# A change to a kernel

A Trainium2 kernel in raw Bass. Each change is traced through the code before it is run; then its result is given, and at the end why.

## The inputs

From the reference program:

~~~python
D_MODEL = 1024
BATCH = 1
SEQ = 2048
DEPTH = 1
DEC_BATCH = 8
DEC_SEQ = 1
PAST_LEN = 16384
PAGE_SIZE = 128
MIX_W = D_MODEL
H_A = D_MODEL // 256
DK = 128
DV = 128
W_A = H_A * DV
QKV_DIM = 2 * H_A * DK + H_A * DV
CONV_W = 4
DN_CHUNK = 64
W_B = MIX_W - W_A
H_B = 4
DH_B = W_B // H_B
GM_CHUNK = 128
D_FF = 4 * D_MODEL
OFF_G = QKV_DIM
OFF_A = OFF_G + W_A
OFF_B = OFF_A + H_A
OFF_U = OFF_B + H_A
OFF_V = OFF_U + W_B
PROJ_DIM = OFF_V + W_B
EPS = 1e-6
kernel_name = "hymba_gdn_gmlp_decode_step"
_drawn_inputs = setup_inputs
def setup_inputs(seed: int = 0) -> dict:
    key = jax.random.key(seed)
    ks = jax.random.split(key, 20)
    f32 = jnp.float32
    def nrm(k, shape, scale):
        return jax.random.normal(k, shape, f32) * scale
    dt = jnp.exp(jax.random.uniform(ks[8], (DEPTH, H_A), f32, math.log(1e-3), math.log(1e-1)))
    return {
        'x_prompt': nrm(ks[0], (BATCH, SEQ, D_MODEL), 1.0),
        'x_sample': nrm(ks[1], (DEC_BATCH, DEC_SEQ, D_MODEL), 1.0),
        'state_delta': nrm(ks[2], (DEPTH, DEC_BATCH, H_A, DK, DV), 0.05),
        'state_conv': nrm(ks[3], (DEPTH, DEC_BATCH, CONV_W - 1, QKV_DIM), 1.0),
        'norm_mix_g': 1.0 + nrm(ks[4], (DEPTH, D_MODEL), 0.05),
        'w_in': nrm(ks[5], (DEPTH, D_MODEL, PROJ_DIM), D_MODEL ** -0.5),
        'conv_w': nrm(ks[6], (DEPTH, CONV_W, QKV_DIM), CONV_W ** -0.5),
        'A_log': jnp.log(jax.random.uniform(ks[7], (DEPTH, H_A), f32, 1.0, 16.0)),
        'dt_bias': dt + jnp.log(-jnp.expm1(-dt)),
        'o_norm_g': 1.0 + nrm(ks[9], (DEPTH, DV), 0.05),
        'v_norm_g': 1.0 + nrm(ks[10], (DEPTH, W_B), 0.05),
        'w_s': nrm(ks[11], (DEPTH, H_B, GM_CHUNK, GM_CHUNK), GM_CHUNK ** -0.5),
        'b_s': 1.0 + nrm(ks[12], (DEPTH, H_B, GM_CHUNK), 0.1),
        'w_o': nrm(ks[13], (DEPTH, MIX_W, D_MODEL), MIX_W ** -0.5),
        'norm_ffn_g': 1.0 + nrm(ks[14], (DEPTH, D_MODEL), 0.05),
        'w_up': nrm(ks[15], (DEPTH, D_MODEL, D_FF), D_MODEL ** -0.5),
        'w_down': nrm(ks[16], (DEPTH, D_FF, D_MODEL), D_FF ** -0.5),
        'norm_f_g': 1.0 + nrm(ks[17], (D_MODEL,), 0.05),
    }
def setup_inputs(seed=0):
    import zlib
    import numpy as np
    out = dict(_drawn_inputs(seed))
    spreads = {}
    factors = {'o_norm_g': 3.177}
    for name, (base, spread) in spreads.items():
        noise = np.random.default_rng([zlib.crc32(name.encode()), seed]).standard_normal(out[name].shape)
        drawn = base * np.exp(spread * noise) if base else spread * noise
        out[name] = __import__('jax').numpy.asarray(drawn.astype(out[name].dtype))
    for name, factor in factors.items():
        out[name] = (out[name] * factor).astype(out[name].dtype)
    return out
~~~

## The kernel

This version passes the check below. Parts that the changes do not touch are left out, as marked.

~~~python
from contextlib import ExitStack
import concourse.bass as bass
from concourse import mybir
F32 = mybir.dt.float32
F32R = mybir.dt.float32r
I32 = mybir.dt.int32
ALU = mybir.AluOpType
ACT = mybir.ActivationFunctionType
AX = mybir.AxisListType
P = 128
D = 1024
KT = D // P
T = 2048
NCH = T // P
NS = 8
# ... lines 16 to 18 left out
HW = H * DK
# ... lines 20 to 24 left out
FF = 4 * D
BLK = 1024
NBT = BLK // P
GH = 2
NG = FF // P // GH
# ... lines 30 to 32 left out
def heads(ap, n=H):
    return ap.rearrange("p (h d) -> p h d", h=n)
# ... lines 35 to 51 left out
def rsqrt(eng, sem, base, r, m, tmp, fused=False):
# ... lines 53 to 76 left out
        last = pe.matmul(out, wh, xh, start=False, stop=stop and k == n - 1, skip_group_check=skip)
    return last
class Stats:
    def __init__(self, c, st, tag, junk):
        self.c, self.junk = c, junk
        self.ss, self.ms, self.rt, self.rs = (st.sb(tag + n, [P, 10]) for n in ("ss", "ms", "rt", "rs"))
        self.squared, self.ms_made, self.refined = c.sem(tag + "squared"), c.sem(tag + "ms_made"), c.sem(tag + "refined")
    def square(self, act, m, col, src, r=P):
        wait(act, self.squared, m)
        act.activation(self.junk[0:r, :], src, ACT.Square, accum_out=self.ss[0:r, col:col + 1]).then_inc(self.squared, 1)
    def scales(self, eng, pair, col, n=2, r=P):
        eng.wait_ge(self.squared, pair * 2 + n)
        cols = slice(col, col + n)
        eng.tensor_scalar(self.ms[0:r, cols], self.ss[0:r, cols], 1.0 / D, EPS, ALU.mult, ALU.add).then_inc(self.ms_made, 1)
        eng.wait_ge(self.ms_made, pair + 1)
        rsqrt(eng, self.refined, pair * RSQRT_STEPS, self.rs[0:r, cols], self.ms[0:r, cols], self.rt[0:r, cols])
    def scaled(self, eng, pair, col, out, src, gain, r=P):
        eng.wait_ge(self.refined, (pair + 1) * RSQRT_STEPS)
        return eng.scalar_tensor_tensor(out=out, in0=src, scalar=self.rs[0:r, col:col + 1], in1=gain[0:r, :],
                                        op0=ALU.mult, op1=ALU.mult)
# ... lines 97 to 99 left out
        self.gain, self.xn, self.hi, self.lo, self.bank, self.two_banks = gain, xn, hi, lo, bank, two_banks
# ... lines 101 to 113 left out
    def cut_hi(self, act, m, k, cols, r=P):
# ... lines 115 to 118 left out
    def cut_lo(self, dve, m, k, cols, r=P):
# ... lines 120 to 125 left out
class Stage:
    def __init__(self, nc, stack):
        self.nc, self.stack = nc, stack
    def sb(self, name, shape, dt=F32):
        return self.stack.enter_context(self.nc.sbuf_tensor(name, shape, dt))
# ... lines 131 to 151 left out
    sb, sem = st.sb, c.sem
# ... lines 153 to 179 left out
HALF = P // 2
# ... lines 181 to 265 left out
class Keys:
    def __init__(self, c, io, room, bank, ga_exp):
        self.c, self.io, self.bank, self.ga_exp = c, io, bank, ga_exp
        tile = lambda n: room[:, n * HW:(n + 1) * HW]
        self.kt, self.em, self.nm = [tile(0), tile(1)], [tile(2), tile(3)], [tile(4), tile(5)]
        self.blk = room[:, 0:HALF * HALF].rearrange("p (i j) -> p i j", j=HALF)
# ... lines 272 to 286 left out
    def store(self, sp, n):
        sp.wait_ge(self.s["n_made"], n + 1)
        nm, stored = heads(self.nm[n % 2]), self.s[f"n_stored{n % 2}"]
# ... lines 290 to 318 left out
    def scale(self, dve, n):
        c, s, nm, bank = self.c, self.s, self.nm[n % 2], self.bank[n % 2]
# ... lines 321 to 338 left out
        for h in range(H):
            ins = dve.scalar_tensor_tensor(out=head(nm, h), in0=head(bank, h), scalar=c.negb[:, n, h:h + 1],
# ... lines 341 to 345 left out
        blk, s = self.blk, self.s
        if j == 1:
            dve.wait_ge(s["blk_loaded"], 16)
        rows, cols = HALF - 1 - j, j
# ... lines 350 to 357 left out
def project(c, io, stack):
    nc, sem, psum = c.nc, c.sem, c.psum
    st = Stage(nc, stack)
    sb = st.sb
# ... lines 362 to 372 left out
    xn = room[:, 0:2 * D].rearrange("p (a d) -> p a d", a=2)
    gain, junk = room[:, 2 * D:3 * D], room[:, 3 * D:4 * D]
# ... lines 375 to 378 left out
    xs_loaded, gain_loaded = sem("xs_loaded"), sem("gain_loaded")
# ... lines 380 to 401 left out
    with nc.Block() as block:
# ... lines 403 to 449 left out
        def split_hi(eng, t):
# ... lines 451 to 453 left out
            eng.activation(w_hi[t % 2][:, :, 0:m], w_raw[:, t % 2, :, 0:m], ACT.Copy).then_inc(whi_made, 1)
# ... lines 455 to 464 left out
        def _(eng):
# ... lines 466 to 483 left out
            for t in range(NT):
# ... lines 485 to 493 left out
                for g, cols, bank in blocks():
                    eng.wait_ge(p_ready, t * NB5 + g + 1)
                    m = min(cols.stop, T) - cols.start
                    if kind == "ab":
                        ins = eng.activation(c.ab[:, cols], bank[0:2 * H, :], ACT.Copy)
                    elif kind == "conv":
                        ins = eng.activation(line[:, 3 + cols.start:3 + cols.start + m], bank[:, 0:m], ACT.Copy)
                    else:
                        ins = eng.activation(y[:, cols.start:cols.start + m], bank[:, 0:m],
                                             ACT.Silu if kind == "gate" else ACT.Copy)
                    if g == NB5 - 1 and kind != "ab":
                        ins = eng.activation(c.p_s[:, f:f + 1, :], bank[:, m:].unsqueeze(1), ACT.Copy)
                    ins.then_inc(bank_free, 1)
# ... lines 507 to 512 left out
        def _(eng):
            def split_lo(t):
                eng.wait_ge(whi_made, t + 1)
                m = width(t)
                eng.tensor_tensor(w_lo[t % 2][:, :, 0:m], w_raw[:, t % 2, :, 0:m], w_hi[t % 2][:, :, 0:m].bitcast(F32),
                                  ALU.subtract).then_inc(wlo_made, 1)
# ... lines 519 to 525 left out
            def convolve(t, f):
# ... lines 527 to 530 left out
                for j in range(1, 4):
                    eng.wait_ge(conv, (t - 1) * 3 + j)
                    ins = eng.scalar_tensor_tensor(out=y[:], in0=line[:, j:j + T], scalar=tap(j), in1=y[:],
                                                   op0=ALU.mult, op1=ALU.add)
                    if j == 3:
                        ins.then_inc(conv_made, 1)
                    else:
                        ins.then_inc(conv, 1)
                eng.tensor_copy(c.tail[:, f:f + 1, :], line[:, T:T + 3].unsqueeze(1)).then_inc(tail_made, 1)
            eng.wait_ge(gain_loaded, 16)
# ... lines 541 to 548 left out
            eng.tensor_copy(c.taps[:], psum[7][:, 0:NCONV * 28].rearrange("p (f r) -> p f r", r=28)).then_inc(taps_made, 1)
# ... lines 550 to 597 left out
def mix_constants(c, io, ws):
    nc, sem, psum = c.nc, c.sem, c.psum
# ... lines 600 to 607 left out
        eng.affine_select(out=ws, in_=ws, compare_op=ALU.is_ge, fill=0.0, base=0,
                          pattern=[[0, H], [-1, P]], channel_multiplier=1).then_inc(masked, 1)
# ... lines 610 to 614 left out
    def dve(eng):
        eng.wait_ge(turned, 1)
        eng.tensor_copy(c.wsT[:], psum[3][:, :]).then_inc(copied, 1)
# ... lines 618 to 620 left out
def mix(c, io, stack):
    nc, sem, psum = c.nc, c.sem, c.psum
    st = Stage(nc, stack)
    sb = st.sb
# ... lines 625 to 633 left out
    junk, junk_q, vt, gt, gb, dif, emQ, eg = (sb(n, [P, HW]) for n in ("junk", "junk_q", "vt", "gt", "gb", "dif", "emQ", "eg"))
# ... lines 635 to 643 left out
    S, ga = c.S, c.ga
# ... lines 645 to 663 left out
    def by_head(pe, bank, lhsT, rhs, opens=True, closes=True, group=False):
# ... lines 665 to 669 left out
        hi, lo, bank, cols = oT_hi[o % 2], oT_lo[o % 2], (bG, bH)[half], slice(half * 512, (half + 1) * 512)
# ... lines 671 to 677 left out
        last = three_pass(pe, bank, [(hi[:, k, :], lo[:, k, :], c.wo_hi[:, k, cols], c.wo_lo[:, k, cols])
                                     for k in (range(H, KT) if part == 0 else range(H))], start=part == 0, stop=part == 1)
        if part == 1:
            last.then_inc(s["wo_ready"], 1)
    def pe_pass(pe, n):
# ... lines 683 to 739 left out
        if F:
# ... lines 741 to 746 left out
            last.then_inc(s["y_ready"], 1)
    def x1_add(dve, o, half):
        cols = slice(half * 512, (half + 1) * 512)
# ... lines 750 to 752 left out
        dve.tensor_tensor(x1[o % 2][:, cols], (bG, bH)[half], xres[o % 2][:, cols], ALU.add).then_inc(s["x1_made"], 1)
    def build_u(dve, f):
# ... lines 755 to 757 left out
        for b in range(2):
# ... lines 759 to 762 left out
            ins = dve.transpose(u[up:up + q32, :, low:low + q32], t[low:low + q32, :, 0:q32])
        ins.then_inc(s["u_turned"], 1)
    def dve_pass(dve, n):
# ... lines 766 to 769 left out
        if L:
            dve.wait_ge(s["p_ready"], q + 1)
            dve.wait_ge(s["av_made"], q + 1)
            for h in range(H):
                ins = dve.scalar_tensor_tensor(out=head(R, h), in0=head(bO, h), scalar=c.negg[:, q, h:h + 1],
                                               in1=head(av, h), op0=ALU.mult, op1=ALU.add)
            ins.then_inc(s["r_made"], 1)
        if O:
            dve.wait_ge(s["oTa_hi"], o + 1)
            dve.tensor_tensor(oT_lo[o % 2][:, 0:H, :], heads(bX), oT_hi[o % 2][:, 0:H, :].bitcast(F32),
                              ALU.subtract).then_inc(s["oTa_lo"], 1)
        if L:
            dve.wait_ge(s["gm_ready"], q + 1)
            wait(dve, s["oTb_lo"], q)
            dve.tensor_tensor(ob[:], bF, c.b_row[:], ALU.add).then_inc(s["ob_sum"], 1)
# ... lines 785 to 793 left out
        if L:
            dve.wait_ge(s["oTb_hi"], q + 1)
            dve.tensor_tensor(oT_lo[q % 2][:, H:KT, :], heads(ob[:]), oT_hi[q % 2][:, H:KT, :].bitcast(F32),
                              ALU.subtract).then_inc(s["oTb_lo"], 1)
            dve.wait_ge(s["sd_ready"], q + 1)
            for h in range(H):
                ins = dve.scalar_tensor_tensor(out=head(S, h), in0=head(S, h), scalar=ga[:, q, 5, h:h + 1], in1=head(bX, h),
                                               op0=ALU.mult, op1=ALU.add)
            ins.then_inc(s["s_updated"], 1)
            dve.wait_ge(s["o_squared"], q + 1)
            dve.wait_ge(s["epsq_made"], q + 1)
            dve.scalar_tensor_tensor(out=ms[:, 0:H], in0=oss[:], scalar=1.0 / DK, in1=epsq[q % 2][:],
                                     op0=ALU.mult, op1=ALU.add).then_inc(s["ms_made"], 1)
        if F:
            dve.wait_ge(s["vb_squared"], f + 1)
            dve.tensor_scalar(ms[:, H:H + 1], ss8[:], 1.0 / HW, EPS, ALU.mult, ALU.add).then_inc(s["ms_made"], 1)
# ... lines 810 to 812 left out
        if L:
            wait(dve, s["oT_ready"], q)
            dve.tensor_tensor(heads(oa[:]), heads(bO), along(rs[:, 0:H]), ALU.mult).then_inc(s["oa_part"], 1)
        if F:
# ... lines 817 to 819 left out
            dve.tensor_tensor(heads(av[:]), heads(vt[:]), along(c.alpha[:, f, :]), ALU.mult).then_inc(s["av_made"], 1)
            dve.wait_ge(s["q_squared"], f + 1)
            dve.tensor_scalar(epsq[f % 2][:], ssq[:], EPS, DK * EPS, ALU.add, ALU.mult).then_inc(s["epsq_made"], 1)
        if F:
# ... lines 824 to 828 left out
            dve.wait_ge(s["y_ready"], f + 1)
            dve.tensor_copy(heads(U[0:HALF, :])[:, :, HALF:P], heads(bY[0:HALF, 0:H * HALF])).then_inc(s["u_final"], 1)
    def act_pass(act, n):
# ... lines 832 to 839 left out
        if O:
            act.wait_ge(s["oT_ready"], o + 1)
            wait(act, s["wo_ready"], 2 * (o - 1))
            act.activation(oT_hi[o % 2][:, 0:H, :], heads(bX), ACT.Copy).then_inc(s["oTa_hi"], 1)
        if F:
            act.wait_ge(s["pt_v"], f + 1)
            wait(act, s["av_made"], f)
            act.activation(vt[:], bD, ACT.Copy).then_inc(s["v_copied"], 1)
            act.wait_ge(s["pt_g"], f + 1)
            wait(act, s["gg_made"], f)
            act.activation(gt[:], bE, ACT.Copy).then_inc(s["g_copied"], 1)
        if L:
            act.wait_ge(s["w_ready"], q + 1)
            wait(act, s["sd_ready"], q)
            act.activation(w[:], bY, ACT.Copy).then_inc(s["w_made"], 1)
            act.wait_ge(s["ob_made"], q + 1)
            wait(act, s["wo_ready"], 2 * (q - 1))
            act.activation(oT_hi[q % 2][:, H:KT, :], heads(ob[:]), ACT.Copy).then_inc(s["oTb_hi"], 1)
            act.wait_ge(s["o_ready"], q + 1)
            for h in range(H):
                ins = act.activation(head(sqo, h), head(bO, h), ACT.Square, accum_out=oss[:, h:h + 1])
            ins.then_inc(s["o_squared"], 1)
        if F:
            act.wait_ge(s["pt_k"], f + 1)
            for h in range(H):
                ins = act.activation(head(kd[f % 2], h), head(bE, h), ACT.Copy, scale=ga[:, f, 4, h:h + 1])
            ins.then_inc(s["kd_made"], 1)
            act.wait_ge(s["pt_b"], f + 1)
            wait(act, s["ms_made"], 2 * f)
            act.activation(junk[:], bF, ACT.Square, accum_out=ss8[:]).then_inc(s["vb_squared"], 1)
            act.wait_ge(s["pt_q"], f + 1)
            wait(act, s["epsq_made"], f)
            for h in range(H):
                ins = act.activation(head(junk_q, h), head(bD, h), ACT.Square, accum_out=ssq[:, h:h + 1])
            ins.then_inc(s["q_squared"], 1)
            act.wait_ge(s["x_ready"], f + 1)
            act.activation(xs[:], bY[0:HALF, 0:H * HALF], ACT.Copy).then_inc(s["xs_made"], 1)
    def pool_pass(pool, n):
# ... lines 878 to 882 left out
        if F:
            pool.wait_ge(s["gb_loaded"], 16 * (f + 1))
            pool.tensor_tensor(heads(dif[:]), heads(gb[:]), along(ga[:, f, 2, :]), ALU.subtract).then_inc(s["dif_made"], 1)
# ... lines 886 to 898 left out
        if F:
            pool.wait_ge(s["g_copied"], f + 1)
            pool.tensor_tensor(heads(gg[f % 2][:]), heads(gt[:]), across(c.o_gain[:]), ALU.mult).then_inc(s["gg_made"], 1)
    def load_raw(sp, f):
        wait(sp, s["u_turned"], f - 1)
        wait(sp, s["y_ready"], f - 1)
        for b in range(2):
            sp.dma_start(heads(T64[f % 2][b * HALF:(b + 1) * HALF, :]), tv[b, f]).then_inc(s["t64_loaded"], 16)
        sp.dma_start(N21[f % 2][HALF:P, :], io["n21_dram"][f]).then_inc(s["n21_loaded"], 16)
        wait(sp, s["qk_ready"], f - 1)
        wait(sp, s["qe_made"], f - 1)
        sp.dma_start(heads(qt[f % 2][:]), raw_tile(f, 0)).then_inc(s["qt_loaded"], 16)
# ... lines 911 to 915 left out
        sp.dma_start(heads(kt[f % 2][:]), raw_tile(f, 1)).then_inc(s["kt_loaded"], 16)
        for tile, group, loaded, turned in ((vraw, 2, "v_loaded", "pt_v"), (graw, 3, "gate_loaded", "pt_g"),
                                            (braw, 5, "vb_loaded", "pt_b")):
            wait(sp, s[turned], f)
            sp.dma_start(heads(tile[:]), raw_tile(f, group)).then_inc(s[loaded], 16)
# ... lines 921 to 923 left out
    def sp_pass(sp, n):
# ... lines 925 to 934 left out
        if n < NCH:
            wait(sp, s["ob_made"], n - 1)
            sp.dma_start(heads(ut[n % 2][:]), raw_tile(n, 4)).then_inc(s["ut_loaded"], 16)
# ... lines 938 to 942 left out
    def cut_w_o_hi(act, k):
        act.wait_ge(wo_loaded[k % 2], 16 * (k // 2) + 16)
        act.activation(c.wo_hi[:, k, :], wo_raw[k % 2], ACT.Copy).then_inc(wo_hi_made, 1)
    def cut_w_o_lo(dve, k):
        dve.wait_ge(wo_hi_made, k + 1)
        dve.tensor_tensor(c.wo_lo[:, k, :], wo_raw[k % 2], c.wo_hi[:, k, :].bitcast(F32), ALU.subtract).then_inc(wo_lo_made, 1)
    with nc.Block() as block:
        @block.sync
        def _(sp):
# ... lines 952 to 958 left out
            sp.dma_start(io["new_delta_prompt"][0, 0].rearrange("h k v -> k h v"), heads(S[:])).then_inc(s["delta_stored"], 16)
# ... lines 960 to 991 left out
def sample(c, io, stack):
    nc, sem, psum = c.nc, c.sem, c.psum
    st = Stage(nc, stack)
    sb = st.sb
    N = NS
# ... lines 997 to 1004 left out
    acc, part = sb("s_acc", [P, NCONV, N]), sb("s_part", [P, NCONV, N])
# ... lines 1006 to 1009 left out
    sq = sb("s_sq", [N, 3 * HW])
# ... lines 1011 to 1022 left out
    bank = [b[0:N, :] for b in psum]
# ... lines 1024 to 1028 left out
    with nc.Block() as block:
        @block.sync
        def _(eng):
# ... lines 1032 to 1038 left out
            eng.dma_start(io["new_conv_sample"][0, :, 0:2, :], io["state_conv"][0, :, 1:3, :]).then_inc(s["stored"], 16)
            eng.wait_ge(s["rows_made"], 6)
            eng.dma_start(io["new_conv_sample"][0, :, 2, :], rows[:]).then_inc(s["stored"], 16)
            eng.dma_start(io["new_conv_prompt"][0, 0], prow[:]).then_inc(s["stored"], 16)
            eng.wait_ge(s["tok_made"], 1)
            eng.dma_start(io["new_gmlp_v_sample"][0, :, 0, :], tok[5][:]).then_inc(s["stored"], 16)
            eng.wait_ge(s["outer_added"], 8)
            eng.dma_start(io["new_delta_sample"][0].rearrange("b h k v -> k (b h) v"), states[:]).then_inc(s["stored"], 16)
            eng.wait_ge(s["stored"], 16 * 5)
        @block.tensor
        def _(pe):
# ... lines 1050 to 1054 left out
            pe.transpose(bank[6][:, 0:8], c.ab[:, T:TW], c.ident[0:8, 0:8]).then_inc(s["ab_turned"], 1)
# ... lines 1056 to 1070 left out
            pe.matmul(psum[3][:, 0:N * H], c.ones[0:N, :], egm[:].rearrange("t b h -> t (b h)"), start=True, stop=True).then_inc(s["eg_ready"], 1)
# ... lines 1072 to 1096 left out
            for half in range(2):
                cols = slice(half * 512, (half + 1) * 512)
                three_pass(pe, y_banks[half], [(oT_hi[:, k, :], oT_lo[:, k, :], c.wo_hi[:, k, cols], c.wo_lo[:, k, cols])
                                               for k in range(KT)]).then_inc(s["y_ready"], 1)
# ... lines 1101 to 1111 left out
        def _(act):
# ... lines 1113 to 1119 left out
            for i, bk in enumerate((0, 1, 5)):
                act.activation(sq[:, i * HW:(i + 1) * HW], bank[bk], ACT.Square).then_inc(s["squared"], 1)
            act.wait_ge(g_made, 1)
            own_a.did(act, act.activation(eg[:], g[:, 0, :], ACT.Exp))
            act.activation(egm[:, 0, :], eg[:], ACT.Copy).then_inc(s["rest_made"], 1)
            act.wait_ge(s["o_summed"], 1)
            act.activation(sq[:, 0:HW], o[:], ACT.Square).then_inc(s["osq"], 1)
            act.wait_ge(s["oT_ready"], 1)
            act.activation(oT_hi[:], psum[7][:, 0:KT * N].rearrange("p (k t) -> p k t", k=KT), ACT.Copy).then_inc(s["oT_hi_made"], 1)
        @block.vector
        def _(dve):
# ... lines 1131 to 1138 left out
            dve.tensor_tensor(acc[:], acc[:], part[:], ALU.add).then_inc(s["acc_made"], 1)
            dve.wait_ge(s["raw_turned"], 1)
            for i in range(3):
                dve.tensor_copy(rows[:, i * 512:(i + 1) * 512], bank[i]).then_inc(s["rows_made"], 1)
                dve.tensor_copy(prow[:, i * 512:(i + 1) * 512], psum[3 + i][0:3, :]).then_inc(s["rows_made"], 1)
# ... lines 1144 to 1150 left out
            dve.tensor_scalar(ms[:, 8:9], ss[:, 8:9], 1.0 / HW, EPS, ALU.mult, ALU.add).then_inc(s["ms_made"], 1)
# ... lines 1152 to 1166 left out
            for h in range(H):
                dve.tensor_tensor(km[:, h], kT[:, h, :].unsqueeze(1).to_broadcast([P, N, N]), c.eye8[:], ALU.mult)
                ins = dve.tensor_tensor(qm[:, h], qT[:, h, :].unsqueeze(1).to_broadcast([P, N, N]), c.eye8[:], ALU.mult)
            ins.then_inc(s["masks_made"], 1)
            dve.wait_ge(s["eg_ready"], 1)
            dve.tensor_copy(egb[:], psum[3][:, 0:N * H].rearrange("p (b h) -> p b h", h=H)).then_inc(s["egb_made"], 1)
# ... lines 1173 to 1185 left out
            dve.tensor_tensor(o[:], o[:], qk_prod[:], ALU.add).then_inc(s["o_summed"], 1)
# ... lines 1187 to 1191 left out
            dve.tensor_scalar(oms[:], oss[:], 1.0 / DK, EPS, ALU.mult, ALU.add).then_inc(s["oms_made"], 1)
# ... lines 1193 to 1196 left out
            def update(u):
# ... lines 1198 to 1201 left out
                dve.tensor_tensor(part_s, outer_banks[u % 4].rearrange("p (b v) -> p b v", b=4), part_s,
                                  ALU.add).then_inc(s["outer_added"], 1)
# ... lines 1204 to 1206 left out
            dve.tensor_tensor(oT_lo[:], psum[7][:, 0:KT * N].rearrange("p (k t) -> p k t", k=KT), oT_hi[:].bitcast(F32),
                              ALU.subtract).then_inc(s["oT_lo_made"], 1)
            for u in range(4):
                update(u)
            for half in range(2):
                cols = slice(half * 512, (half + 1) * 512)
                dve.wait_ge(s["y_ready"], half + 1)
                did(dve.tensor_tensor(c.x_s[:, cols], y_banks[half], c.x_s[:, cols], ALU.add))
            for u in range(4, 8):
                update(u)
def ffn(c, io, stack):
    nc, sem, psum = c.nc, c.sem, c.psum
    st = Stage(nc, stack)
# ... lines 1220 to 1225 stand in the diff
    h_lo = sb("h_lo", [P, KT, W], F32R)
    up_raw = sb("up_raw", [P, 2, KT, P])
    dn_raw = sb("dn_raw", [P, D])
    up_hi = [sb(f"up_hi{i}", [P, KT, P], F32R) for i in range(2)]
# ... lines 1230 to 1237 stand in the diff
    relu = sb("relu", [P, NZ * ZW])
    sqr = sb("sqr", [P, ZW])
# ... lines 1240 to 1246 stand in the diff
    out_made = [sem(f"out_made{b}") for b in range(2)]
    row_scaled = sem("row_scaled")
    stored = [sem(f"stored{i}") for i in range(2)]
# ... lines 1250 to 1255 stand in the diff
    UNITS = (2 * NBT, 2 * NBT + 2)
    def slot(blk, m):
        return acc[:, (blk * NBT + m) % ACCS, :]
    def zblocks(blk, i):
# ... lines 1260 to 1271 stand in the diff
        @block.sync
        def _(eng):
            def load_rows(blk, m):
                row = blk * BLK + m * P
                eng.dma_start(slot(blk, m), io["x1_dram"][row:row + P, :]).then_inc(acc_loaded[blk][m % 4], 16)
            def store_rows(blk, m):
                row = blk * BLK + m * P
                eng.wait_ge(out_made[blk], m + 1)
                eng.dma_start(io["y_prompt"][0, row:row + P, :], slot(blk, m)).then_inc(stored[m % 2], 16)
            def weights(tn, p, up, dn):
                if up is not None:
                    eng.wait_ge(s["up_lo_made"], tn + 1)
                    eng.dma_start(up_raw[:, p], w_up[:, :, bass.ds(up * P, P)]).then_inc(up_loaded[p], 16)
                if dn is not None:
                    eng.wait_ge(s["dn_lo_made"], tn + 1)
                    eng.dma_start(dn_raw[:], w_down[bass.ds(dn * P, P), :]).then_inc(s["dn_loaded"], 16)
            eng.dma_start(gain[:], io["norm_ffn_g"][0:1, :].to_broadcast([P, D])).then_inc(s["gain_loaded"], 16)
# ... lines 1289 to 1296 left out
            eng.dma_start(fgain[:], io["norm_f_g"].rearrange("(a d) -> a d", a=1).to_broadcast([P, D])).then_inc(s["fgain_loaded"], 16)
            for m in range(4):
                load_rows(1, m)
            for blk in range(2):
# ... lines 1301 to 1304 left out
                if blk == 0:
                    weights(NTL - 2, 0, 0, NTL - 1)
                    weights(NTL - 1, 1, 1, 0)
                    for m in range(NBT):
                        if 2 <= m < 6:
                            eng.wait_ge(stored[m % 2], 16 * (m // 2))
                            load_rows(1, m + 2)
                        elif m >= 6:
                            eng.wait_ge(stored[m % 2], 16 * (m // 2))
                        if m < 4:
                            store_rows(0, m)
                        elif m == 5:
                            store_rows(0, 4)
                            store_rows(0, 5)
                        elif m > 5:
# ... lines 1320 to 1332 stand in the diff
            for pair in range(NBT // 2):
                norms[0].scales(pool, pair, 2 * pair)
            norms[1].scales(pool, 0, 0)
            norms[1].scales(pool, 1, 2)
            pool.wait_ge(s["fgain_loaded"], 16)
            for pair in range(2):
                finals[0].scales(pool, pair, 2 * pair)
                for m in (2 * pair, 2 * pair + 1):
                    row = slot(0, m)
                    pool.tensor_tensor(row, row, finals[0].rs[:, m:m + 1].to_broadcast([P, D]), ALU.mult).then_inc(row_scaled, 1)
                    pool.wait_ge(row_scaled, m + 1)
                    pool.tensor_tensor(row, row, fgain[:], ALU.mult).then_inc(out_made[0], 1)
            norms[1].scales(pool, 2, 4)
            norms[1].scales(pool, 3, 6)
# ... lines 1347 to 1355 stand in the diff
                act.wait_ge(up_loaded[p], (t - p) * 8 + 16)
                wait(act, s["z_ready"], (t - 1) * NZ + 1)
                act.activation(up_hi[p][:], up_raw[:, p], ACT.Copy).then_inc(s["up_hi_made"], 1)
            def group(blk, gi, par, last):
                for j in range(GH):
                    t = blk * NTL + gi * GH + j
                    if not (last and blk == 1 and j == GH - 1):
                        up_hi_cut(t + 1, (j + 1) % 2)
                    act.wait_ge(s["dn_loaded"], t * 16 + 16)
                    act.wait_ge(s["y_ready"], outputs_before(blk, gi) + 1)
                    act.activation(dn_hi[:, j, :], dn_raw[:], ACT.Copy).then_inc(s["dn_hi_made"], 1)
                    for b, cols, bank in zblocks(blk, par * GH + j):
                        q = t * NZ + b
                        act.wait_ge(s["z_ready"], q + 2)
                        act.wait_ge(s["sqr_made"], q + 1)
                        rl = relu[:, cols]
                        act.activation(rl, bank, ACT.Relu).then_inc(s["relu_made"], 1)
                        act.wait_ge(s["relu_made"], q + 1 + ZB)
                        act.activation(z_hi[:, j, cols], rl, ACT.Square).then_inc(s["zhi_made"], 1)
            def square(blk, m):
# ... lines 1376 to 1385 stand in the diff
            for m in range(NBT):
                if m % 2 == 0 and m + 2 < NBT:
                    square(0, m + 2)
                    square(0, m + 3)
                cut_hi(0, m)
            with act.Fori(0, NG // 2 - 1) as ii:
                for par in range(2):
                    group(0, ii * 2 + par, par, False)
            group(0, NG - 2, 0, False)
            group(0, NG - 1, 1, True)
            act.wait_ge(s["sqr_made"], NTL * NZ + 2)
            act.wait_ge(s["zhi_made"], NTL * NZ)
            for m in range(4):
                square(1, m)
            act.wait_ge(norms[1].squared, 4)
            for m in range(NBT):
# ... lines 1402 to 1404 left out
            act.wait_ge(finals[0].squared, NBT)
            for m in (4, 5):
                square(1, m)
            cut_hi(1, 4)
            for m in (6, 7):
                square(1, m)
            norms[1].square(act, NBT, NBT, c.x_s[:], NS)
            for m in range(5, NBT):
                cut_hi(1, m)
            norms[1].cut_hi(act, NBT, 0, slice(BLK, W), NS)
            act.wait_ge(norms[1].squared, NBT + 1)
            with act.Fori(0, NG // 2 - 1) as ii:
                for par in range(2):
                    group(1, ii * 2 + par, par, False)
            group(1, NG - 2, 0, False)
# ... lines 1420 to 1429 stand in the diff
                dve.wait_ge(s["up_hi_made"], t + 1)
                dve.tensor_tensor(up_lo[p][:], up_raw[:, p], up_hi[p][:].bitcast(F32), ALU.subtract).then_inc(s["up_lo_made"], 1)
            def add(blk, gi, unit):
                u, toks, half, bank, dst = unit
                dve.wait_ge(s["y_ready"], outputs_before(blk, gi) + u + 2)
                dve.tensor_tensor(dst, bank, dst, ALU.add).then_inc(s["y_added"], 1)
            def group(blk, gi, par, last):
                for j in range(GH):
                    t = blk * NTL + gi * GH + j
                    if not (last and blk == 1 and j == GH - 1):
                        up_lo_cut(t + 1, (j + 1) % 2)
                    dve.wait_ge(s["dn_hi_made"], t + 1)
                    dve.tensor_tensor(dn_lo[:, j, :], dn_raw[:], dn_hi[:, j, :].bitcast(F32), ALU.subtract).then_inc(s["dn_lo_made"], 1)
                    for b, cols, bank in zblocks(blk, par * GH + j):
                        q = t * NZ + b
                        dve.wait_ge(s["relu_made"], q + 1 + ZB)
                        dve.wait_ge(s["zlo_made"], q + 1)
                        sq = sqr[:, 0:cols.stop - cols.start]
# ... lines 1448 to 1454 stand in the diff
            def normalise(blk, m):
                norms[blk].normalise(dve, m, m, m // 2, m, slot(blk, m))
            def finish(blk, m):
                row = slot(blk, m)
# ... lines 1459 to 1468 stand in the diff
                if m + 1 < NBT:
                    normalise(0, m + 1)
                cut_lo(0, m)
            with dve.Fori(0, NG // 2 - 1) as ii:
                for par in range(2):
                    group(0, ii * 2 + par, par, False)
            group(0, NG - 2, 0, False)
            group(0, NG - 1, 1, True)
            us = units(0)
            for m in range(NBT):
                add(0, NG - 1, us[2 * m])
                add(0, NG - 1, us[2 * m + 1])
# ... lines 1481 to 1485 left out
            for m in range(4, NBT):
                if m + 1 < NBT:
                    normalise(1, m + 1)
                else:
                    norms[1].normalise(dve, NBT, 0, NBT // 2, NBT, c.x_s[:], NS)
                cut_lo(1, m)
            norms[1].cut_lo(dve, NBT, 0, slice(BLK, W), NS)
            for m in range(4, NBT):
                finish(0, m)
            with dve.Fori(0, NG // 2 - 1) as ii:
                for par in range(2):
                    group(1, ii * 2 + par, par, False)
            group(1, NG - 2, 0, False)
            group(1, NG - 1, 1, True)
# ... lines 1500 to 1511 stand in the diff
                b, cols, bank = zb
                pe.wait_ge(s["relu_made"], t * NZ + b + 1)
                three_pass(pe, bank, [(up_hi[p][:, k, :], up_lo[p][:, k, :], h_hi[:, k, cols], h_lo[:, k, cols])
                                      for k in range(KT)]).then_inc(s["z_ready"], 1)
            def up_tile(blk, gi, par, j):
                t = blk * NTL + gi * GH + j
                pe.wait_ge(s["up_lo_made"], t + 1)
                for zb in zblocks(blk, par * GH + j):
                    up_block(t, j % 2, zb)
# ... lines 1521 to 1528 stand in the diff
                before = outputs_before(blk, gi)
                pe.wait_ge(s["zlo_made"], t * NZ + (GH - 1) * NZ + 1)
                pe.wait_ge(s["dn_lo_made"], t + GH - 1)
                pe.wait_ge(s["y_added"], before + 1)
                for unit in us[0:ZB]:
                    down(unit, range(GH - 1), True, False)
                pe.wait_ge(s["zlo_made"], t * NZ + GH * NZ + 1)
                pe.wait_ge(s["dn_lo_made"], t + GH)
                for unit in us[0:ZB]:
                    down(unit, [GH - 1], False, True).then_inc(s["y_ready"], 1)
                for unit in us[ZB:]:
                    pe.wait_ge(s["y_added"], before + unit[0] - ZB + 2)
                    down(unit, range(GH), True, True).then_inc(s["y_ready"], 1)
                    if between and unit[0] % 2:
                        between(unit[0] // 2)
            def group(blk, gi, par):
                for j in range(GH):
                    up_tile(blk, gi, par, j)
                down_group(blk, gi)
            def turn(blk, m):
                norms[blk].turn(pe, m, m % 4)
            def first_block(blk, b):
                zb = zblocks(blk, 0)
                tiles = (3, 6, NBT)[b]
                if b == 0:
# ... lines 1554 to 1559 stand in the diff
            for blk in range(2):
                if blk == 0:
                    for m in range(4):
                        turn(0, m)
                first_block(blk, 0)
                for m in range(4, NBT):
                    turn(blk, m)
                    if m == 6:
                        first_block(blk, 1)
                if blk == 1:
                    norms[1].turn(pe, NBT, 0, NS)
# ... lines 1571 to 1574 left out
                with pe.Fori(1, NG // 2 - (1 if blk == 0 else 0)) as ii:
                    for par in range(2):
                        group(blk, ii * 2 + par, par)
                if blk == 0:
# ... lines 1579 to 1581 left out
                    pe.wait_ge(s["relu_made"], NTL * NZ + ZB)
                    down_group(0, NG - 1, lambda m: turn(1, m - 2) if 2 <= m < 6 else None)
def build(nc, named):
    with ExitStack() as stack:
        c, io = Shared(), named
# ... lines 1587 to 1592 left out
        def use(st):
            mine = []
            def sem(name):
                mine.append(st.enter_context(nc.semaphore(name)))
# ... lines 1597 to 1609 left out
            zeroing.append((st, zero))
        use(stack)
        io["p_dram"] = nc.dram_tensor("p_dram", (NF * P, T), F32).ap()
        io["x1_dram"] = nc.dram_tensor("x1_dram", (T, D), F32).ap()
        io["g_dram"] = nc.dram_tensor("g_dram", (NCH * H, P), F32).ap()
        io["n_dram"] = nc.dram_tensor("n_dram", (2 * H * NCH, HALF * HALF), F32).ap()
        io["n21_dram"] = nc.dram_tensor("n21_dram", (NCH, HALF, H * HALF), F32).ap()
        io["t_dram"] = nc.dram_tensor("t_dram", (2 * H * NCH, HALF * HALF), F32).ap()
# ... lines 1618 to 1624 stand in the diff
            c.upto = keep.sb("upto", [P, P])
            c.eye8 = keep.sb("eye8", [P, NS, NS])
            c.p_s = keep.sb("p_s", [P, NF, NS])
            c.tail = keep.sb("tail", [P, NCONV, 3])
            c.taps = keep.sb("taps", [P, NCONV, 28])
            c.ab_room = keep.sb("ab", [P, TW])
            c.ab = c.ab_room[0:2 * H, :]
            c.ga = keep.sb("ga", [P, NCH, 6, H])
            c.alpha, c.negb, c.negg = (keep.sb(n, [P, NCH, H]) for n in ("alpha", "negb", "negg"))
# ... lines 1634 to 1640 left out
                c.S = k2.sb("S", [P, HW])
# ... lines 1642 to 1671 left out
    arrays, io = {}, {}
# ... lines 1673 to 1675 left out
        io[name] = nc.dram_tensor(f"in_{name}_dram", a.shape, _mybir.dt.from_np(a.dtype), kind="ExternalInput").ap()
    for name, shape in _OUTS:
        io[name] = nc.dram_tensor(f"out_{name}_dram", shape, _mybir.dt.float32, kind="ExternalOutput").ap()
# ... lines 1679 to 1681 left out
~~~

## The check

Each version is built for the chip and then run in the instruction-level simulator with its race detector on. The run must end, and the outputs must be finite and agree with the reference within bounds. A version can fail by a data race, a semaphore race, a deadlock, NaN or inf, wrong values, a read of memory that it has not written, or a refusal by the build. The simulator fills memory that was never written with NaN and refuses most reads of bytes that still belong to an earlier tile.

## Change 1, to the kernel above

~~~diff
--- before.py
+++ after.py
@@ -1220,6 +1220,7 @@
     sb = lambda name, shape, dt=F32: st.sb("f_" + name, shape, dt)
     n = NS
     W = BLK + n
+    PAD = 32
     ACCS = 12
     acc = sb("acc", [P, ACCS, D])
     h_hi = sb("h_hi", [P, KT, W], F32R)
@@ -1230,8 +1231,9 @@
     up_lo = [sb(f"up_lo{i}", [P, KT, P], F32R) for i in range(2)]
     dn_hi = sb("dn_hi", [P, GH, D], F32R)
     dn_lo = sb("dn_lo", [P, GH, D], F32R)
-    z_hi = sb("z_hi", [P, GH, W], F32R)
-    z_lo = sb("z_lo", [P, GH, W], F32R)
+    z = sb("z", [P, GH, 2 * (BLK + PAD)], F32R)
+    z_hi, z_sample, z_lo = z[:, :, 0:W], z[:, :, BLK:BLK + 2 * PAD], z[:, :, BLK + 2 * PAD:]
+    s_acc = c.x_s_room
     NZ = 3
     ZW = W // NZ
     ZB = 4
@@ -1240,7 +1242,7 @@
     xn = sb("xn", [P, 2, D])
     gain, fgain = sb("gain", [P, D]), sb("fgain", [P, D])
     names = """up_loaded0 up_loaded1 dn_loaded up_hi_made up_lo_made dn_hi_made dn_lo_made z_ready relu_made zhi_made
-        sqr_made zlo_made y_ready y_added gain_loaded fgain_loaded""".split()
+        sqr_made zlo_made y_ready y_added gain_loaded fgain_loaded z_padded s_saved s_zeroed s_placed low_moved s_summed s_final s_stored""".split()
     s = {nm: sem("f_" + nm) for nm in names}
     up_loaded = [s["up_loaded0"], s["up_loaded1"]]
     acc_loaded = [[sem(f"acc_loaded{b}_{i}") for i in range(4)] for b in range(2)]
@@ -1250,6 +1252,8 @@
     junk = relu[:, 0:D]
     norms = [Norm(c, st, f"fn{b}_", gain, junk, xn, h_hi, h_lo, lambda k, half: psum[2 + half], True) for b in range(2)]
     finals = [Stats(c, st, f"ff{b}_", junk) for b in range(2)]
+    final_s = Stats(c, st, "ffs_", junk)
+    s_low = xn[0:n, 0, :]
     w_up = io["w_up"][0].rearrange("(k p) n -> p k n", p=P)
     w_down = io["w_down"][0]
     NTL = FF // P
@@ -1260,12 +1264,13 @@
         ends = (ZW, 2 * ZW, W if blk else BLK)
         return [(b, slice(b * ZW, ends[b]), psum[(i * NZ + b) % ZB][:, 0:ends[b] - b * ZW]) for b in range(NZ)]
     def units(blk):
-        out = [(u, slice((u // 2) * P, (u // 2 + 1) * P), u % 2, psum[ZB + u % ZB][:, :],
-                slot(blk, u // 2)[:, (u % 2) * 512:(u % 2 + 1) * 512]) for u in range(2 * NBT)]
-        if blk == 1:
-            out += [(u, slice(BLK, W), u % 2, psum[ZB + u % ZB][0:n, :], c.x_s[:, (u % 2) * 512:(u % 2 + 1) * 512])
-                    for u in range(2 * NBT, UNITS[1])]
+        before = 2 * blk
+        out = sample_units() if blk == 1 else []
+        out += [(u + before, slice((u // 2) * P, (u // 2 + 1) * P), u % 2, psum[ZB + (u + before) % ZB][:, :],
+                 slot(blk, u // 2)[:, (u % 2) * 512:(u % 2 + 1) * 512]) for u in range(2 * NBT)]
         return out
+    def sample_units():
+        return [(u, None, u, psum[ZB + u][0:2 * PAD, :], s_acc[:, u * 512:(u + 1) * 512]) for u in range(2)]
     def outputs_before(blk, gi):
         return (NG * UNITS[0] if blk else 0) + gi * UNITS[blk]
     with nc.Block() as block:
@@ -1320,13 +1325,13 @@
                             store_rows(0, m)
                 else:
                     weights(2 * NTL - 2, 0, None, NTL - 1)
+            eng.wait_ge(s["s_final"], 1)
+            eng.dma_start(io["y_sample"].rearrange("b s d -> (b s) d"), s_acc[0:n, :]).then_inc(s["s_stored"], 16)
             for m in range(NBT):
                 eng.wait_ge(stored[m % 2], 16 * (NBT // 2 + m // 2))
                 store_rows(1, m)
-            eng.wait_ge(out_made[1], NBT + 1)
+            eng.wait_ge(s["s_stored"], 16)
             eng.wait_ge(stored[0], 16 * NBT)
-            eng.dma_start(io["y_sample"].rearrange("b s d -> (b s) d"), c.x_s[:]).then_inc(stored[0], 16)
-            eng.wait_ge(stored[0], 16 * NBT + 16)
             eng.wait_ge(stored[1], 16 * NBT)
         @block.gpsimd
         def _(pool):
@@ -1347,9 +1352,9 @@
             norms[1].scales(pool, 4, 8, 1, NS)
             finals[0].scales(pool, 2, 4)
             finals[0].scales(pool, 3, 6)
+            final_s.scales(pool, 0, 0, 1, NS)
             for pair in range(NBT // 2):
                 finals[1].scales(pool, pair, 2 * pair)
-            finals[1].scales(pool, NBT // 2, NBT, 1, NS)
         @block.scalar
         def _(act):
             def up_hi_cut(t, p):
@@ -1376,10 +1381,14 @@
                 act.wait_ge(acc_loaded[blk][m % 4], 16 * (m // 4) + 16)
                 norms[blk].square(act, m, m, slot(blk, m))
             def finished_square(blk, m):
-                act.wait_ge(s["y_added"], outputs_before(blk, NG - 1) + 2 * m + 3)
+                act.wait_ge(s["y_added"], outputs_before(blk, NG - 1) + 2 * blk + 2 * m + 3)
                 finals[blk].square(act, m, m, slot(blk, m))
             def cut_hi(blk, m):
                 norms[blk].cut_hi(act, m, m % 4, slice(m * P, (m + 1) * P))
+            act.activation(z_sample, heads(c.ident[:], GH), ACT.Copy, scale=0.0).then_inc(s["z_padded"], 1)
+            act.activation(s_low, c.x_s[:], ACT.Copy).then_inc(s["s_saved"], 1)
+            act.wait_ge(s["s_zeroed"], 1)
+            act.activation(c.x_s[:], s_low, ACT.Copy).then_inc(s["s_placed"], 1)
             square(0, 0)
             square(0, 1)
             up_hi_cut(0, 0)
@@ -1420,10 +1429,12 @@
             group(1, NG - 1, 1, True)
             act.wait_ge(s["sqr_made"], 2 * NTL * NZ + 2)
             act.wait_ge(s["zhi_made"], 2 * NTL * NZ)
+            act.wait_ge(s["y_added"], outputs_before(1, NG - 1) + 3)
+            act.activation(s_low, s_acc[PAD:PAD + n, :], ACT.Copy).then_inc(s["low_moved"], 1)
+            act.wait_ge(s["s_summed"], 1)
+            final_s.square(act, 0, 0, s_acc[0:n, :], NS)
             for m in range(NBT):
                 finished_square(1, m)
-            act.wait_ge(s["y_added"], outputs_before(1, NG) + 1)
-            finals[1].square(act, NBT, NBT, c.x_s[:], NS)
         @block.vector
         def _(dve):
             def up_lo_cut(t, p):
@@ -1448,7 +1459,12 @@
                         dve.tensor_tensor(sq, relu[:, cols], relu[:, cols], ALU.mult).then_inc(s["sqr_made"], 1)
                         dve.wait_ge(s["zhi_made"], q + 1)
                         dve.wait_ge(s["sqr_made"], q + 3)
-                        dve.tensor_tensor(z_lo[:, j, cols], sq, z_hi[:, j, cols].bitcast(F32), ALU.subtract).then_inc(s["zlo_made"], 1)
+                        if cols.stop > BLK:
+                            ends = slice(BLK, W)
+                            dve.tensor_tensor(z_sample[:, j, PAD:PAD + n], sq[:, BLK - cols.start:], z_hi[:, j, ends].bitcast(F32), ALU.subtract)
+                        cols = slice(cols.start, min(cols.stop, BLK))
+                        dve.tensor_tensor(z_lo[:, j, cols], sq[:, 0:cols.stop - cols.start], z_hi[:, j, cols].bitcast(F32),
+                                          ALU.subtract).then_inc(s["zlo_made"], 1)
                 if not last:
                     for unit in units(blk):
                         add(blk, gi, unit)
@@ -1459,10 +1475,13 @@
                 finals[blk].scaled(dve, m // 2, m, row, row, fgain).then_inc(out_made[blk], 1)
             def cut_lo(blk, m):
                 norms[blk].cut_lo(dve, m, m % 4, slice(m * P, (m + 1) * P))
+            dve.wait_ge(s["s_saved"], 1)
+            dve.memset(s_acc[:], 0.0).then_inc(s["s_zeroed"], 1)
             dve.sem_inc(s["zlo_made"], 1)
             dve.sem_inc(s["sqr_made"], 2)
             dve.sem_inc(s["y_added"], 1)
             dve.wait_ge(s["gain_loaded"], 16)
+            dve.wait_ge(s["s_placed"], 1)
             normalise(0, 0)
             up_lo_cut(0, 0)
             for m in range(NBT):
@@ -1500,12 +1519,16 @@
             for unit in units(1):
                 add(1, NG - 1, unit)
                 u = unit[0]
-                if u % 4 == 3 and u > 4:
-                    finish(1, (u - 7) // 2)
-                    finish(1, (u - 7) // 2 + 1)
+                if u == 3:
+                    dve.wait_ge(s["low_moved"], 1)
+                    dve.tensor_tensor(s_acc[0:n, :], s_acc[0:n, :], s_low, ALU.add).then_inc(s["s_summed"], 1)
+                elif u % 4 == 1 and u > 6:
+                    if u == 9:
+                        final_s.scaled(dve, 0, 0, s_acc[0:n, :], s_acc[0:n, :], fgain, NS).then_inc(s["s_final"], 1)
+                    finish(1, (u - 9) // 2)
+                    finish(1, (u - 9) // 2 + 1)
             finish(1, NBT - 2)
             finish(1, NBT - 1)
-            finals[1].scaled(dve, NBT // 2, NBT, c.x_s[:], c.x_s[:], fgain, NS).then_inc(out_made[1], 1)
         @block.tensor
         def _(pe):
             def up_block(t, p, zb):
@@ -1521,8 +1544,23 @@
             def down(unit, js, first, last):
                 u, toks, half, bank, _ = unit
                 cols = slice(half * 512, (half + 1) * 512)
+                if toks is None:
+                    return down_sample(bank, js, cols, first, last)
                 return three_pass(pe, bank, [(z_hi[:, j, toks], z_lo[:, j, toks], dn_hi[:, j, cols], dn_lo[:, j, cols]) for j in js],
                                   start=first, stop=last)
+            def down_sample(bank, js, cols, first, last):
+                for j in js:
+                    both = lambda: pe.matmul(bank, z_sample[:, j, :], dn_hi[:, j, cols], start=first and j == 0,
+                                             stop=last and j == GH - 1, skip_group_check=True)
+                    high = lambda: pe.matmul(bank[0:PAD, :], z_sample[:, j, 0:PAD], dn_lo[:, j, cols], start=False, stop=False,
+                                             skip_group_check=True)
+                    if j == 0:
+                        both()
+                        ins = high()
+                    else:
+                        high()
+                        ins = both()
+                return ins
             def down_group(blk, gi, between=None):
                 us = units(blk)
                 t = blk * NTL + gi * GH
@@ -1554,6 +1592,7 @@
                     pe.wait_ge(s["up_lo_made"], blk * NTL + 1)
                 pe.wait_ge(norms[blk].lo_made, 2 * tiles + (2 if b == 2 and blk == 1 else 0))
                 up_block(blk * NTL, 0, zb[b])
+            pe.wait_ge(s["z_padded"], 1)
             pe.sem_inc(s["relu_made"], ZB)
             pe.sem_inc(s["z_ready"], 1)
             pe.sem_inc(s["y_ready"], 1)
@@ -1618,7 +1657,8 @@
         c.psum = [stack.enter_context(nc.psum_tensor(f"bank{i}", [P, 512], F32)) for i in range(8)]
         keep = Stage(nc, stack)
         c.ident = keep.sb("ident", [P, P])
-        c.x_s = keep.sb("x_s", [NS, D])
+        c.x_s_room = keep.sb("x_s", [HALF, D])
+        c.x_s = c.x_s_room[0:NS, :]
         with ExitStack() as mixing:
             keep = Stage(nc, mixing)
             c.ones = keep.sb("ones", [P, P])
~~~

### Trace

1. The diff in order.
 - `z` [P,2,2112] F32R replaces `z_hi`/`z_lo`. Its views are `z_hi` 0:1032, `z_sample` 1024:1088 and `z_lo` 1088:2112. `s_acc` is `c.x_s_room`, [64,1024].
 - Eight semaphores are added, and `final_s` shares `junk`. `s_low` is `xn[0:8,0,:]`.
 - In `units(1)` the two sample units move to the front, with 64-row banks `psum[4]` and `psum[5]`. Prompt units are numbered 2..17.
 - SP stores `y_sample` first, on `s_stored`.
 - Pool runs `final_s.scales` before `finals[1]`.
 - ACT zeroes the pads, saves and restores `x_s`, shifts `finished_square` by 2, and moves the low rows and sample square ahead of the prompt squares.
 - DVE clears `s_acc`, splits the `z_lo` write, sums the sample rows and reorders the finishes.
 - PE gains `down_sample` and a wait on `z_padded`.
 - `x_s` grows to 64 rows.

2. Layout of `z`. `z_sample` columns 0..7 are z_hi's 1024..1031, 8..31 are pad, 32..39 hold the low part and 40..63 are pad. `z_lo` starts at 1088, so nothing overlaps. Prompt reads of `z_lo` stop at 1024, its exact width.

3. Are the pads written before use? `act.activation(z_sample, heads(c.ident[:], GH), ..., scale=0.0)` has shape [128,2,64] on both sides and writes zeros. `pe.wait_ge(s["z_padded"], 1)` precedes PE's initial increments. ACT's later writes of columns 1024..1031 follow waits on PE progress, so that WAW is ordered too.

4. Space in ffn, bytes per partition: acc 49152, h 66048, up_raw and dn_raw 12288, up_hi/lo 16384, dn_hi/lo 16384, z 16896, relu 4128, sqr 1376, xn 8192, gains 8192, statistics about 800, ident 512, x_s 4096. The total is 204448. The Trainium skill's SBUF page gives about 208 KiB usable, so the room is about 8 KiB.

5. Start of `x_s`. ACT copies `x_s` to `s_low` (`s_saved`). DVE waits, runs memset on 64 rows (`s_zeroed`), and ACT waits and restores (`s_placed`). DVE waits for `s_placed` before `normalise(0, 0)` can overwrite `xn`. ACT's read of `s_low` after its own write is ordered through DVE. This cycle closes.

6. DVE split, third block of blk 1: cols 688:1032. `sq[:, 336:]` is 8 wide against z columns 1024:1032, written to `PAD:PAD+8`. Then cols becomes 688:1024 with `sq[:, 0:336]`. The first instruction carries no increment and the second does. DVE is strict FIFO, and the kernel's `km`/`qm` loop covers unmarked writes by the last increment in the same way. In blk 0 every stop is at most 1024, so the branch is skipped.

7. `down_sample`. The first call has j=0: `both` starts 64 rows, then `high` adds rows 0..31. The second call has j=1: `high`, then `both` with stop. The start flag occurs once, on the first write of the bank, and covers both quadrants that later accumulate, as the PSUM page requires. Rows 0..7 get hi·hi + hi·lo, and rows 32..39 get lo·hi: the three products. Pad rows add zero. Are operands overwritten while PE reads them? ACT's next `dn_hi` and z writes wait for `y_ready >= outputs_before + 1`, which covers all the earlier group's units.

8. Unit numbering: u=0,1 use psum 4,5; u=2,3 use 6,7; u=4 returns to 4. For `us[ZB:]`, u=4 waits for `before + 2`, which is the initial one plus unit 0. The last, u=17, waits for `before + 15`, so unit 13 has been added. The totals stay at 18 per group.

9. Tail, possible deadlock. ACT waits for `outputs_before + 3`, meaning units 0 and 1 are added, then moves rows 32..39 to `s_low`. DVE adds u=2 and 3, waits for `low_moved`, then sums; the wait transitively orders its own adds 0 and 1. ACT waits for `s_summed` and squares. `finished_square(1, 0)` needs +5 (units 0..3) and m=1 needs +7 (units 0..5), both earlier than the finish at u=9. The finishes at 9, 13 and 17 take rows 0..5, and 6, 7 follow. SP takes `s_final` before the rows. `stored[0]` ends at 128 with eight stores. No cycle appears.

10. Statistics. `final_s.scales(pool, 0, 0, 1, NS)` waits for `squared >= 1`, supplied once. `scaled` at u=9 waits for refinement. `s_acc[0:8]` is only read by ACT meanwhile, so these counts agree.

11. Does every square into the shared `junk` stay ordered? `Stats.square` runs `wait(act, self.squared, m)` and then writes `self.junk[0:r, :]`. The `ss` columns are distinct, so this wait protects only `junk`. Across Stats objects the kernel adds explicit waits: `act.wait_ge(norms[1].squared, 4)` before the finals[0] squares, `act.wait_ge(finals[0].squared, NBT)` before `square(1, 4)`, and `act.wait_ge(norms[1].squared, NBT + 1)` before relu is reused. DVE similarly waits for its own `zlo_made` before rewriting `sqr`.

12. The new handover is `final_s.square(act, 0, 0, s_acc[0:n, :], NS)`, then `finished_square(1, 0)`. The latter waits for `y_added` +5, then for `finals[1].squared` at 0, which orders nothing. `y_added` +5 is raised by DVE's add of u=3, before `s_summed`, so it was met before the sample square was issued. Nothing between the two waits for `final_s.squared`. Both write `relu[0:8, 0:1024]`.

13. Is queue order enough? The ScalarE queue is strict FIFO, and the Trainium skill's ScalarE page says back-to-back ACTIVATEs overlap by about 93 ns. That describes dispatch order and overlap, not a completion fence. The values in `junk` are never used, so no output would be wrong. Whether the detector reports this rests on same-engine write pairs counting; the ACT waits in step 11, useful for nothing else, indicate that they do. The old order had the sample square inside finals[1], behind `squared >= NBT`; the new object loses that wait.

14. Weighing: layout, arithmetic, space and progress close. The remaining fault is the pair of unordered ACT writes to `junk` at the tail, present on every schedule. The forecast is a data race report, with a pass possible if the detector accepts in-order writes of one engine.

Verdict before the run: it fails with a data race (chance of passing: 35 in 100).

### Result

The version failed with a data race.

~~~text
RaceCondition: Single-core race (core 0)
WRITE(f_relu) without proper synchronization with prior op WRITE(f_relu) which is Activation instruction #1194, but this WRITE is only synchronized with Activation instructions through #1193.
Prior Instruction I-12641 : ACT Activation wait:S[f_s_summed]>=1 out=[dt.float32@f_relu_set:[[1032, 8], [1, 1024]], dt.float32@ffs_ss_set:[[10, 8], [1, 1]]] in=[dt.float32@x_s_set:[[1024, 8], [1, 1024]], 0, 1, 0] func=ActivationFunctionType.Square  update:S[ffs_squared]++1
Current Instruction I-12643 : ACT Activation wait:S[f_y_added]>=531 out=[dt.float32@f_relu_set:[[1032, 128], [1, 1024]], dt.float32@ff1_ss_set:[[10, 128], [1, 1]]] in=[dt.float32@f_acc_set+8192:[[12288, 128], [1, 1024]], 0, 1, 0] func=ActivationFunctionType.Square  update:S[ff1_squared]++1
~~~

## Trying a fix

Steps 12 and 13 found this: I-12641 is the `final_s` square, I-12643 the first `finished_square(1, 0)`, both writing `f_relu` through `junk`. Its `f_y_added` wait at 531 leaves #1194 uncovered. The repair is a wait on `final_s.squared`, whose increment #1194 itself carries.

~~~diff
--- before.py
+++ after.py
@@ -1434,4 +1434,5 @@
             act.wait_ge(s["s_summed"], 1)
             final_s.square(act, 0, 0, s_acc[0:n, :], NS)
+            act.wait_ge(final_s.squared, 1)
             for m in range(NBT):
                 finished_square(1, m)
~~~

The sample square raises `final_s.squared` to 1 on completion, so the new wait orders its `junk` write before all eight prompt squares. It needs nothing from a later instruction and cannot deadlock. Later prompt squares already wait for `finals[1].squared`. No space or count changes. What remains is a fault hidden behind this late instruction, in the final scaling, the stores or the sample values; the counts there appear to agree. Chance of passing: 91 in 100.

The patched version passed the check.

The pass confirms that the pair is ordered and that no second fault stood behind it in this check; the patched version was not run on a chip. The wait is a cure: the first prompt square starts after the sample square has completed. It gives up only the overlap of those two, and no part of the change. Counting the sample square first in `finals[1]` would order it only if the prompt squares' own waits on ACT rose by one, with new counts for Pool and DVE as well; that was not run.

## Why change 1 failed

The rule comes from the message: in this check an ACT write of SBUF bytes that an earlier ACT write also names needs a wait that covers the earlier one's completion, or an explicit drain between them. It does not reach PE's accumulation: the matmuls of `down_sample` write one PSUM bank with no wait between `both()` and `high()`, and the patched version passed. Before the change the sample square was number `NBT` of `finals[1]`, so its own wait for eight earlier squares ordered it. No printed line reads the squares left in `junk`, and the sums go to separate `ss` tiles. By that code only the checker objects; no chip run was made.

The trace in hindsight. The forecast was right, and step 12 decided it: the shared `junk` under two counters, with the wait at `outputs_before` + 5 met before `s_summed`. Step 13 drew the detector's rule from the waits in step 11, partly a guess, since the `finals[0]` squares said to follow `act.wait_ge(norms[1].squared, 4)` stand in left-out lines. The result settles that doubt for ACT: its own pair of writes is reported. The first run reached the tail past the start-up copy, the `z` split and the sample sums without an earlier report, and the patched version then ran to the end with outputs within bounds. The recounts of 204448 bytes, +15 for unit 17 and 128 for `stored[0]` hold. Step 1 counts only the eight new semaphores in `names`; `final_s` adds three more through `Stats`.

To carry over. When a change moves a write of a shared scratch tile to an object with its own semaphore, check that the next writer of that tile, even on the same engine, has a wait that covers that write's completion, on the new semaphore or on something that follows from it, or, on the same engine, an explicit drain between them.
